# A change to a kernel

A Trainium2 kernel in raw Bass. Each change is traced through the code before it is run; then its result is given, and at the end why.

## The inputs

From the reference program:

~~~python
D_MODEL = 1024
BATCH = 1
SEQ = 256
DEPTH = 2
HEAD_DIM = 64
BLOCK = 128
LRU_WIDTH = D_MODEL // 2
LRU_BLOCKS = 8
LRU_BLOCK = LRU_WIDTH // LRU_BLOCKS
CONV_WIDTH = 4
LRU_C = 8.0
FOX_HEADS = (D_MODEL // 2) // HEAD_DIM
DIL_HEADS = (D_MODEL // 2) // HEAD_DIM
DIL_PATTERN = ((128, 1), (512, 4), (2048, 16))
SWA_Q_HEADS = (D_MODEL // 2) // HEAD_DIM
SWA_KV_HEADS = 2
SWA_WINDOW = 128
MEM_LEN = 256
XA_HEADS = 4
XA_HEAD_DIM = D_MODEL // XA_HEADS
D_FF = 4 * D_MODEL
ROPE_THETA = 10000.0
EPS = 1e-6
N_EVEN = (DEPTH + 1) // 2
N_ODD = DEPTH // 2
FOX_W = FOX_HEADS * HEAD_DIM
DIL_W = DIL_HEADS * HEAD_DIM
SWA_QW = SWA_Q_HEADS * HEAD_DIM
SWA_KW = SWA_KV_HEADS * HEAD_DIM
AB_IN = 2 * LRU_WIDTH + 3 * FOX_W + FOX_HEADS
AB_MIX = LRU_WIDTH + FOX_W
CD_IN = 3 * DIL_W + SWA_QW + 2 * SWA_KW
CD_MIX = DIL_W + SWA_QW
DEPTH_2 = 1
GRID_W = 64
N_Q_HEADS = 8
N_KV_HEADS = 2
ATTN_WIDTH = N_Q_HEADS * HEAD_DIM
KV_WIDTH = N_KV_HEADS * HEAD_DIM
Q_BLOCK = 128
DN_HEADS = 8
def setup_inputs(seed=0):
    out = dict(first_inputs(seed))
    for name, value in second_inputs(seed + 1).items():
        if name != "x":
            out[name + "_2"] = value
    return out
def setup_inputs(seed=0):
    import zlib
    import numpy as np
    out = dict(_drawn_inputs(seed))
    spreads = {}
    factors = {'lru_b_a': 8.0,
     'lru_b_i': 3.425,
     'cd_sink': 8.0,
     'xa_norm': 3.073,
     'b_ada_2': 5.005,
     'norm1_w_2': 3.358,
     'q_norm_w_2': 8.0,
     'k_norm_w_2': 8.0,
     'dn_norm_w_2': 7.719,
     'norm2_w_2': 3.332}
    for name, (base, spread) in spreads.items():
        noise = np.random.default_rng([zlib.crc32(name.encode()), seed]).standard_normal(out[name].shape)
        drawn = base * np.exp(spread * noise) if base else spread * noise
        out[name] = __import__('jax').numpy.asarray(drawn.astype(out[name].dtype))
    for name, factor in factors.items():
        out[name] = (out[name] * factor).astype(out[name].dtype)
    return out
~~~

## The kernel

This version passes the check below. Parts that the changes do not touch are left out, as marked.

~~~python
import math
from contextlib import ExitStack
import numpy as np
import concourse.bass as bass
from concourse import mybir
F32 = mybir.dt.float32
ALU = mybir.AluOpType
ACT = mybir.ActivationFunctionType
AX = mybir.AxisListType
P = 128
S = 256
D = 1024
DC = D // P
TT = S // P
# ... lines 15 to 17 left out
NE = 16
CAP = 2 * S // NE
EG = P // CAP
# ... lines 21 to 24 left out
UNIT = DC * 512
# ... lines 26 to 44 left out
def constants():
    c = np.zeros((P, NCON), np.float32)
    def put(name, a):
        at, n = CONS[name]
        a = np.asarray(a, np.float32).reshape(a.shape[0], -1)
        c[:a.shape[0], at:at + n] = a
    i = np.arange(P)
    put("ident", np.eye(P))
    put("ones", np.ones((P, P)))
    put("ehd", np.arange(16)[None, None, :] == 2 * np.arange(DC)[None, :, None] + (i // HD)[:, None, None])
    def rotation(width):
        m = np.zeros((P, P))
# ... lines 57 to 63 left out
    put("rot1", rotation(64))
    put("rot2", rotation(32))
    s, t = i[:, None], i[None, :]
    put("cum", np.stack([s <= t, s >= t], 1))
    pos = np.arange(S, dtype=np.float32)
    inv = np.float32(10000.0) ** (-np.arange(32, dtype=np.float32) / np.float32(32))
    ang = pos[None, :] * inv[i % 32][:, None]
    put("cos1", np.cos(ang))
    put("sin1", np.sin(ang))
    fr = np.float32(10000.0) ** (-(np.arange(16, dtype=np.float32) * np.float32(2.0) / np.float32(32)))
    where = np.where((i % 64 < 32)[:, None], np.floor(pos / 64)[None, :], (pos % 64)[None, :]).astype(np.float32)
    ang = where * fr[i % 16][:, None]
    put("cos2", np.cos(ang))
    put("sin2", np.sin(ang))
    q = np.arange(S)[:, None]
    k = np.arange(S)[None, :]
    d = q - k
    def blocks(m):
        return m.reshape(2, P, S).transpose(1, 0, 2)
    put("m_fox", blocks(np.where(d >= 0, 0.0, NEG)))
    times = ((d >= 0) & (d <= 128)).astype(int) + ((d >= 0) & (d % 4 == 0)) + ((d >= 0) & (d % 16 == 0))
# ... lines 85 to 91 stand in the diff
ADA_TURN = (2, 3, 4, 6, 7, 8)
ADA_DONE = (6, 8, 10, 14, 16, 16)
def dense_units(a):
    ada_units = {}
# ... lines 96 to 98 left out
    def matrix(w, n=D, c0=0):
        for c in range(c0, c0 + n, 512):
            unit(w, 0, D, c, min(512, c0 + n - c))
    matrix(a["ab_w_in"], 2560)
    matrix(a["ab_w_out"])
    for layer in range(2):
        if layer:
            matrix(a["cd_w_in"], 2048)
            unit(a["cd_w_kv"], 0, D, 0, 384)
            matrix(a["cd_w_out"])
        matrix(a["xa_w_kv"][layer], 2 * D)
        matrix(a["xa_w_q"][layer])
        matrix(a["xa_w_o"][layer])
        for i in range(8):
            unit(a["mlp_w_up"][layer], 0, D, 512 * i, 512)
            if i in ADA_AFTER:
                ada_units[len(units)] = len(ada_units)
                unit(a["w_ada_2"], 0, D, 512 * (len(ada_units) - 1), 512)
        for c in range(0, D, 512):
            for r in range(0, FF, D):
                unit(a["mlp_w_down"][layer], r, D, c, 512)
    for c0 in (1280, 768, 0):
        unit(a["w_in_2"], 0, D, c0, 512)
    unit(a["w_kv_2"], 0, D, 0, 384)
    for c0 in (1792, 2304):
        unit(a["w_in_2"], 0, D, c0, 512)
    gates_at = len(units)
    unit(a["w_in_2"], 0, D, 2848, 512)
    unit(a["w_in_2"], 0, D, 3360, 512)
    for c0 in (3872, 4384):
        unit(a["w_in_2"], 0, D, c0, 512)
    unit(a["w_attn_up_2"], 0, 512, 0, D)
    unit(a["w_dn_up_2"], 0, 512, 0, D)
    matrix(a["w_o_2"])
    return units, ada_units, gates_at
def program(nc, a, out, plan):
    ctx = ExitStack()
    with ctx:
        def sb(name, n):
            return ctx.enter_context(nc.sbuf_tensor(name, [P, n], F32))
        def sem(name):
            return ctx.enter_context(nc.semaphore(name))
        ring = sb("ring", SLOTS * UNIT)
# ... lines 142 to 148 stand in the diff
            if len(shape) == 2:
                return v.rearrange("p (a b) -> p a b", a=shape[0])
            if len(shape) == 3:
                return v.rearrange("p (a b c) -> p a b c", a=shape[0], b=shape[1])
# ... lines 153 to 156 left out
        def con(name, *shape):
            return view(cons, CONS[name][0], *(shape or (CONS[name][1],)))
        ident, ones, eps = con("ident"), con("ones"), con("eps")
        cum, neg = con("cum", 2, P), con("neg", 2, P)
        ehd = con("ehd", DC, 16)
        LATE = CONS["rot1"][0]
        w_f, w_ba, w_rt = view(small_w, 0, DC, 8), view(small_w, 64, DC, 32), view(small_w, 320, DC, NE)
        xT, hT, memT = view(xTt, 0, DC, S), view(hTt, 0, DC, S), view(side, 0, DC, S)
        qT, kT, vt, yT = (view(arena, 2048 * i, *((2, 1024) if i == 2 else (DC, S))) for i in range(4))
        pr2, pr, pT = view(arena, 8192, 4, 2, S), view(arena, 9216, 2, 2, S), view(arena, 10240, 2, 512)
        sq, epsm = view(arena, 8192, DC, S), view(more, 1152, P)
# ... lines 168 to 181 left out
        vh = [view(arena, 11264 + 512 * i, 4, P) for i in range(3)] + [view(more, 0, 4, P)]
        quarters = [more[:, S * i:S * (i + 1)] for i in range(4)]
# ... lines 184 to 186 left out
        cth, dzt = view(arena, 5120, 4, S), view(more, 0, 4, S)
# ... lines 188 to 198 left out
        d_vf, d_vs, d_v2 = view(more, 0, 2, 8, HD), view(arena, 7168, 2, 8, HD), view(arena, 8192, 2, 8, HD)
        osq = view(arena, 8192, 4, S)
        dnT = view(arena, 3072, 4, S)
        h2t, xe = (lru_w_, rtp), (view(hTt, 0, 4, 512), view(arena, 8192, 4, 512))
        rw = [more[0:NE, S * i:S * (i + 1)] for i in range(4)]
        Ph, Pq = view(arena, 10240, 2, 512), view(side, 1024, 2, 2 * P)
        tg, hg = view(side, 0, 2, S), view(side, 512, 2, S)
        hgT, yq, PGq = view(side, 1536, 2, 2, P), view(arena, 11264, 2, S), view(arena, 11776, 2, S)
        sat = [0]
        def small(*shape):
            v = view(sml, sat[0], *shape)
            sat[0] += math.prod(shape)
            return v
        hba, hbi, c4 = small(4), small(4), small(4)
        sp_t = [small(4) for _ in range(4)]
        nmx, den, es, mxr = small(2, 2), small(2, 2), small(2, 2), small(2, 2)
        csil, modc, g1s, g2s, wq8, hgt1 = small(8), small(48), small(8), small(8), small(1), small(8)
        beta, gl, gct, ekd = small(2, NE), small(2, NE), small(2, NE), small(2, NE)
        sp_a = [small(2, NE) for _ in range(4)]
        alog = small(NE)
# ... lines 219 to 224 stand in the diff
        NDENSE = len(units)
        NU = 6
        LSLOT, ASLOT, TSLOT, GSLOT, R0, R1 = ((GATES_AT - SLOTS + i) % SLOTS for i in range(SLOTS))
        slot_of = [u % SLOTS for u in range(GATES_AT)] + [R0, R1, R0, R1, R0, R1, LSLOT, R0]
        d_LT, d_AT, d_TT = (view(ring, i * UNIT, 2, 16, P) for i in (LSLOT, ASLOT, TSLOT))
        def last_in(slot, u):
            before = [v for v in range(u) if slot_of[v] == slot]
# ... lines 232 to 241 left out
        for e in range(NE):
            for j in range(NU):
                units.append((a["w_experts"][NU * e + j], D, 512))
                slot_of.append(ESLOT[(NU * e + j) % len(ESLOT)])
        nth = [slot_of[:u + 1].count(slot_of[u]) for u in range(len(units))]
        sga, sgd = view(ring, GSLOT * UNIT, DC, S), view(ring, GSLOT * UNIT + DC * S, DC, S)
        loaded = [sem(f"slot_loaded{i}") for i in range(SLOTS + 2)]
        filled = [sem(f"bank_filled{i}") for i in range(8)]
        freed = [sem(f"bank_freed{i}") for i in range(8)]
        small_w_in, filler_ready = sem("small_weights_loaded"), sem("filler_rows")
        small_in, late_in, lru_w_in = sem("small_loaded"), sem("constants_loaded"), sem("lru_w_loaded")
        x_in, mem_in, out_sent = sem("x_loaded"), sem("mem_loaded"), sem("out_sent")
        hs_ready = sem("h_scaled")
        vw_ready, vh_ready, vp_ready, v_ready = sem("value_weights_summed"), sem("memory_summed"), sem("value_copied"), sem("values")
        ws_ready, q_copied, q_ready = sem("weights_and_rows_summed"), sem("first_product_copied"), sem("quarters")
        norm_sq, h_ready = sem("norm_squares"), sem("h_ready")
        sum_ready, raw_ready = sem("squares_summed"), sem("raw_rows")
        mn_ready = sem("mem_normed")
        pads, uc_ready, gin_ready, gth_ready = sem("pads_zeroed"), sem("u_convolved"), sem("gelu_inner"), sem("gelu_tanh")
        hb_ready, ly_ready, la_ready = sem("half_biases"), sem("lru_exponent"), sem("lru_decay")
        lw_ready, lx_ready, lru_out = sem("lru_ratio"), sem("lru_root"), sem("lru_out")
        sp_abs, sp_exp, f_ready = sem("softplus_abs"), sem("softplus_exp"), sem("forget_cumulated")
        rot_ready = sem("rotated")
        mx_ready, p_ready, pn_ready, pt_ready = sem("row_max"), sem("probs_raw"), sem("probs_scaled"), sem("probs_turned")
        hid_ready = sem("mlp_squared")
        c_tanh, c_ready, ada_ready = sem("c_tanh"), sem("c_silu"), sem("modulation_rows_summed")
        cin_ready, cv_ready, cvt_ready, cvs_ready = sem("conv_in"), sem("convolved"), sem("conv_tanh"), sem("conv_silu")
        l2_sq, l2_ready = sem("head_squares"), sem("head_normed")
        ba_th, g_ready, gc_ready, gx_ready = sem("beta_tanh"), sem("log_decay"), sem("cumulated"), sem("decay_rate")
        dd_ready, dec_ready, er_ready = sem("decay_diff"), sem("decay_exp"), sem("decay_row_exp")
        kg_ready, kd_ready, ekd_ready, ekx_ready = sem("decayed_kq"), sem("decayed_k_rows"), sem("tile_decay"), sem("tile_exp")
# ... lines 273 to 278 stand in the diff
        dve_step, act_step = sem("dve_step"), sem("act_step")
        blocks_out, blocks_in, inv_out = sem("blocks_stored"), sem("blocks_loaded"), sem("inverses_stored")
        tc_in, tt_in, t64_in = sem("small_inverses_loaded"), sem("diagonals_loaded"), sem("wide_inverses_loaded")
        one_ready, tt_zero, t64_zero, solved = sem("identity"), sem("diagonals_zeroed"), sem("wide_zeroed"), sem("solved")
        inv_ready, s_zero = sem("head_roots_inverted"), sem("states_zeroed")
# ... lines 284 to 292 left out
        for _s, _h in STAGES:
            FIRST_HEAD[_s] = sum(HEADS[s] for s in FIRST_HEAD)
# ... lines 295 to 300 left out
        TOK = (slice(0, P), slice(P, S))
        FEAT = (slice(0, S), slice(S, 2 * S))
        product_done, down_unit, value_unit = {}, {}, {}
        def wide_sum(k):
            return wsum[2][:, k, :] if k < 3 else rs[:, :]
        NORMS = ("ab", "mem", "xa0", "mlp0", "cd", "xa1", "mlp1", "final", "n1", "n2")
        SUMMED = ("mem", "xa0", "mlp0", "cd", "xa1", "mlp1", "final")
        FOLDED = ("mlp0", "cd", "mlp1")
        def raw(k):
# ... lines 310 to 316 left out
        def copied(eng, *names):
            for name in names:
                b, _, use = fillings[name]
                eng.wait_ge(freed[b], use)
# ... lines 321 to 330 left out
        def _(pe):
            at, bank, hs = [0], [0], [0]
            def fill(name, b=None):
                if b is None:
                    b = bank[0]
                    bank[0] = (b + 1) % 4
                if taken[b]:
                    pe.wait_ge(freed[b], taken[b])
                taken[b] += 1
                fillings[name] = (b, None, taken[b])
                return pb[:, b, :]
            def mark(ins, name, complete=True, u=None):
                b, _, use = fillings[name]
                marks[b] += 1
                ins.then_inc(filled[b], 1)
                if complete:
                    fillings[name] = (b, marks[b], use)
                if u is not None:
                    unit_read[u] = (b, marks[b])
# ... lines 350 to 356 left out
            def mm(o, l, r, st, sp):
                return nc.tensor.matmul(o, l, r, start=st, stop=sp)
            def chunk_wait(signal):
                base = hs[0]
                hs[0] += 8
                return lambda k: pe.wait_ge(signal, base + k + 1)
            def columns(tag, rhs, kc=DC, ready=None, middle=None, banks=(None, None), order=None):
                w, u = take()
                nt = w.shape[2] // P
                for b in range(0, nt, 2):
                    ps = fill(f"{tag}{b // 2}", banks[b // 2])
                    for j in range(2):
                        for i, k in enumerate(order or range(kc)):
                            if ready is not None and b == 0 and j == 0:
                                ready(i)
                            last = mm(ps[:, j * S:(j + 1) * S], w[:, k, (b + j) * P:(b + j + 1) * P],
# ... lines 373 to 382 stand in the diff
                pe.wait_ge(sum_ready, SUMMED.index(tag) + 1)
                mark(mm(ps[:, 0:S], ones, squares_[:, 0, :], True, True), f"norm_{tag}")
            def rows(tag, lhs, w, u, c0, n):
                for t in range(TT):
# ... lines 387 to 390 left out
                    mark(last, f"{tag}{t}", u=u if t == TT - 1 else None)
            def twice(tag, w):
                for g in range(2):
                    ps = fill(f"{tag}{g}")
                    for k in range(DC):
                        last = mm(ps[:, 0:S], w[:, k, g * P:(g + 1) * P], hT[:, k, :], k == 0, k == DC - 1)
                    mark(last, f"{tag}{g}")
            def norm(tag, sq=sq):
                ps = fill(f"norm_{tag}")
                for c in range(DC):
                    pe.wait_ge(norm_sq, 8 * NORMS.index(tag) + c + 1)
                    last = mm(ps[:, 0:S], ones, sq[:, c, :], c == 0, c == DC - 1)
                mark(last, f"norm_{tag}")
            gate_unit = [None, None]
            def gates(n, part, parts, b=None):
# ... lines 406 to 410 left out
                for m in range(2 * DC * part // parts, 2 * DC * (part + 1) // parts):
                    j, k = divmod(m, DC)
                    c = 2 * (n % 2) + j
                    last = mm(ps[:, j * S:(j + 1) * S], w[:, k, c * P:(c + 1) * P], hT[:, k, :], k == 0, k == DC - 1)
# ... lines 415 to 573 left out
            def turn_gates(e):
                pe.wait_ge(PG_ready, e + 1)
                ps = fill(f"pg{e}", 2)
                for t in range(TT):
                    last = nc.tensor.transpose(ps[:, t * P:(t + 1) * P], Pq[:, e % 2, t * P:(t + 1) * P], ident)
                mark(last, f"pg{e}")
# ... lines 580 to 597 left out
            def combine(e):
                copied(pe, f"dn{e}", f"pg{e}")
                for c in range(2):
                    for q in range(4):
                        last = nc.tensor.matmul(pb[:, 4 + q, c * S:(c + 1) * S], yq[quad(q), e % 2, c * P:(c + 1) * P],
                                                PGq[quad(q), e % 2, :], start=e == 0 and c == 0, stop=e == NE - 1,
                                                skip_group_check=True)
# ... lines 605 to 611 left out
            ready = chunk_wait(h_ready)
# ... lines 613 to 640 left out
            def cross(layer):
                columns(f"xk{layer}_0_", raw, ready=lambda k: pe.wait_ge(mn_ready, 9 * layer + k + 1), banks=(5, 6))
# ... lines 643 to 670 left out
                ready = chunk_wait(h_ready)
# ... lines 672 to 689 left out
            def mlp(layer):
                raw_columns(f"up{layer}_0_", f"mlp{layer}")
                ready = chunk_wait(h_ready)
# ... lines 693 to 697 left out
                for i in range(8):
# ... lines 699 to 713 left out
                    for n in order:
# ... lines 715 to 717 left out
                        for k in range(4):
                            if side_ == 0 and n < 2 and k % 2 == 0:
                                pe.wait_ge(hid_ready, 16 * layer + 4 * g + 2 * n + k // 2 + 1)
                            last = nc.tensor.matmul(pq[j[0]][:, FEAT[j[1]]], rows_[l](k), cols_[r](k),
                                                    start=g == 0 and k == 0 and n < 4, stop=g == 3 and k == 3,
                                                    skip_group_check=True)
# ... lines 724 to 737 left out
            ready = chunk_wait(h_ready)
# ... lines 739 to 769 left out
            pe.wait_ge(sum_ready, SUMMED.index("final") + 1)
# ... lines 771 to 773 left out
            pe.wait_ge(norm_sq, 8 * NORMS.index("final") + 16)
# ... lines 775 to 777 left out
            ready = chunk_wait(h_ready)
# ... lines 779 to 951 left out
            for b in range(2):
                ps = [fill(f"do{e}{b}", (0, 6)[e] + b) for e in range(2)]
                for c in (2 * b, 2 * b + 1):
                    for t in range(TT):
# ... lines 956 to 958 left out
                            mm(o[e], (d_vf if t == 0 else d_vs)[:, e, 2 * c, :], d_AT[:, 0, 8 * e + 2 * c + t, :], True, False)
                        for e in range(2):
                            mm(o[e], (d_vf if t == 1 else d_vs)[:, e, 2 * c + 1, :], d_AT[:, 1, 8 * e + 2 * c + t, :], False, False)
                        for e in range(2):
# ... lines 963 to 968 stand in the diff
                ps = fill(f"au{b}")
                for j in range(2):
                    for k in range(4):
                        last = mm(ps[:, j * S:(j + 1) * S], w[:, k, (2 * b + j) * P:(2 * b + j + 1) * P], gaT[:, k, :], k == 0, k == 3)
# ... lines 973 to 975 left out
                if b == 1:
                    head_spread("on", range(2), rs[0:16, :], 3, 5)
            pe.wait_ge(dn_ready, 2)
            w, u = take()
            for b in range(4):
                ps = fill(f"du{b}")
                for j in range(2):
                    for k in range(4):
# ... lines 984 to 999 stand in the diff
                    for c in range(4):
                        last = nc.tensor.transpose(ps[:, c * P:(c + 1) * P], hT[:, 4 * i + c, t * P:(t + 1) * P], ident)
                    mark(last, f"h2_{t}{i}")
            pe.wait_ge(aff_ready, 1)
            ps = fill("affT")
# ... lines 1005 to 1019 stand in the diff
                                  Ph[:, t, g * P:(g + 1) * P], t == 0, t == 1)
# ... lines 1021 to 1035 stand in the diff
        def full(eng, name):
            b, m, _ = fillings[name]
            eng.wait_ge(filled[b], m)
            return pb[:, b, :], freed[b]
        def pairs(ps):
            return ps.rearrange("p (a b) -> p a b", a=2)
        def fours(ps):
            return ps.rearrange("p (a b) -> p a b", a=4)
        @block.sync
        def _(sp):
# ... lines 1046 to 1069 left out
            sp.dma_start(xT, a["xT"].rearrange("(c p) t -> p c t", p=P)).then_inc(x_in, 16)
# ... lines 1071 to 1097 left out
            for c in range(4):
                sp.wait_ge(fin_out, c + 1)
                sp.dma_start(out.rearrange("(c p) t -> p c t", p=P)[:, 2 * c:2 * c + 2, :],
                             xT[:, 2 * c:2 * c + 2, :]).then_inc(out_sent, 16)
            sp.wait_ge(out_sent, 64)
        @block.gpsimd
        def _(pool):
# ... lines 1105 to 1108 left out
            for c in range(DC):
                nc.gpsimd.tensor_scalar(raw(c), memT[:, c, :], col("mem_norm1", c), None, ALU.mult).then_inc(mn_ready, 1)
# ... lines 1111 to 1144 left out
        def _(act):
            def fn(o, i, f, **kw):
                return nc.scalar.activation(o, i, f, **kw)
            steps = [0]
            def link(ins):
                steps[0] += 1
                ins.then_inc(act_step, 1)
                act.wait_ge(act_step, steps[0])
            def copy(name, dst, src=lambda ps: ps, scale=1.0):
                ps, free = full(act, name)
                fn(dst, src(ps), ACT.Copy, scale=scale).then_inc(free, 1)
            def squares(src, names=None, signal=None, base=0, dst=sq):
                for c in range(DC):
                    if names is not None:
                        copied(act, names[c])
                    if signal is not None:
                        act.wait_ge(signal, base + c + 1)
                    fn(dst[:, c, :], src[:, c, :], ACT.Square).then_inc(norm_sq, 1)
            def pair_squares(tag):
                for i in range(4):
                    copied(act, f"{tag}{i // 2}_{i % 2}")
                    fn(sq[:, 2 * i:2 * i + 2, :], xT[:, 2 * i:2 * i + 2, :], ACT.Square).then_inc(norm_sq, 2)
            def root(tag):
                ps, free = full(act, f"norm_{tag}")
                fn(rt[:, :], ps[:, 0:S], ACT.Sqrt, scale=1.0 / D, bias=eps).then_inc(free, 1)
                if tag in ("xa0", "cd", "xa1"):
                    fn(warm, eps, ACT.Exp)
            shifted = [0]
            def shift(at):
                for c in range(DC):
                    shifted[0] += 1
                    act.wait_ge(hs_ready, shifted[0])
                    fn(hT[:, c, :], hT[:, c, :], ACT.Identity, bias=modc[:, at + c:at + c + 1]).then_inc(h_ready, 1)
# ... lines 1178 to 1180 left out
            def gates(n):
                ps, free = full(act, f"sg{n // 2}_{n % 2}")
                dst = (sga, sgd)[n // 4]
                fn(dst[:, 2 * (n % 4):2 * (n % 4) + 2, :], pairs(ps), ACT.Tanh, scale=0.5).then_inc(free, 1)
# ... lines 1185 to 1240 left out
            fn(sp_t[1], sp_t[0], ACT.Exp, scale=-1.0).then_inc(sp_exp, 1)
            fn(csil, col("c", 0, 8), ACT.Tanh, scale=0.5).then_inc(c_tanh, 1)
# ... lines 1243 to 1246 left out
            fn(fz[1], fz[0], ACT.Exp, scale=-1.0).then_inc(sp_exp, 1)
# ... lines 1248 to 1250 left out
            for c in range(4):
                ps, free = full(act, f"lr{c}")
                fn(l_r[:, c, :], ps[:, 0:S], ACT.Tanh, scale=0.5, bias=hba[:, c:c + 1])
                fn(l_i[:, c, :], ps[:, S:2 * S], ACT.Tanh, scale=0.5, bias=hbi[:, c:c + 1]).then_inc(free, 1)
            copy("ab_q0", qT[:, 0:2, :], pairs, 0.125)
            act.wait_ge(gin_ready, 1)
            fn(l_g, l_g, ACT.Tanh, scale=math.sqrt(2.0 / math.pi)).then_inc(gth_ready, 1)
# ... lines 1258 to 1262 left out
            fn(l_r, l_r, ACT.Sqrt, scale=0.5).then_inc(lx_ready, 1)
# ... lines 1264 to 1268 left out
            def mem_squares(i):
                if i in (1, 2):
                    act.wait_ge(mem_in, 16)
                    c = 4 * i - 4
                    fn(hT[:, c:c + 4, :], memT[:, c:c + 4, :], ACT.Square).then_inc(norm_sq, 4)
            paired(FOX, lambda c: yT[:, 4 + c, :], mem_squares)
            def cross(layer, added):
# ... lines 1276 to 1283 left out
                for i in range(2):
                    b, m = product_done["value", layer, i, 0]
                    act.wait_ge(filled[b], m)
                    fn(vt[:, 0, 512 * i:512 * i + S], pb[:, b, 0:S], ACT.Copy).then_inc(vp_ready, 1)
# ... lines 1288 to 1290 left out
            def mlp(layer):
# ... lines 1292 to 1296 left out
                for i in range(2):
# ... lines 1298 to 1303 left out
                    for c in FINISHED[4 * i:4 * i + 4]:
                        copied(act, f"dn{layer}_{c // 4}_{c % 4}")
                        if layer == 0:
                            fn(sq[:, c, :], xT[:, c, :], ACT.Square).then_inc(norm_sq, 1)
                        else:
                            fn(sq[:, c, :], xT[:, c, :], ACT.Square)
                            fn(raw(c), xT[:, c, :], ACT.Square, scale=col("final_norm", c)).then_inc(norm_sq, 2)
# ... lines 1311 to 1327 left out
            fn(rt[:, :], ps[:, 0:S], ACT.Sqrt, scale=1.0 / D, bias=eps2).then_inc(free, 1)
            ps, free = full(act, "norm_final")
            fn(raw(1), ps[:, 0:S], ACT.Sqrt, scale=1.0 / D, bias=eps).then_inc(free, 1)
# ... lines 1331 to 1333 left out
            def head_root(tag, dst, scale):
                ps, free = full(act, f"{tag}_sum")
                fn(dst, ps[0:16, 0:S], ACT.Sqrt, scale=scale, bias=eps[0:16, :]).then_inc(free, 1)
            def silu_tanh(g):
                act.wait_ge(cv_ready, 4 * (g + 1))
                fn(cth, cv[:, (4, 0, 8)[g]:(4, 0, 8)[g] + 4, :], ACT.Tanh, scale=0.5).then_inc(cvt_ready, 1)
            ps, _ = full(act, "ba")
            fn(beta, ps[:, 0:64].rearrange("p (t n) -> p t n", t=2)[:, :, 0:NE], ACT.Tanh, scale=0.5).then_inc(ba_th, 1)
# ... lines 1342 to 1345 left out
            fn(sp_a[1], sp_a[0], ACT.Exp, scale=-1.0).then_inc(sp_exp, 1)
            fn(alog, col("a_log", 0, NE), ACT.Exp).then_inc(sp_exp, 1)
# ... lines 1348 to 1368 left out
            fn(ekd, ekd, ACT.Exp).then_inc(ekx_ready, 1)
            for t in range(TT):
                copy(f"av{t}", gv[:, t, :], lambda ps: ps[:, 0:P])
            for h in range(8):
# ... lines 1373 to 1376 left out
                fn(two, two, ACT.Exp).then_inc(dec_ready, 1)
# ... lines 1378 to 1382 left out
                if h in (5, 7):
                    i = h // 2 - 2
                    ps, _ = full(act, f"dz{i}")
                    fn(dzt[:, 2 * i:2 * i + 2, :], pairs(ps), ACT.Tanh, scale=0.5).then_inc(dzt_ready, 1)
# ... lines 1387 to 1392 left out
            for t in range(TT):
                copy(f"tok0{t}", ktok[:, t, :])
            for t in range(TT):
                copy(f"tok1{t}", vtok[:, t, :], scale=0.5)
# ... lines 1397 to 1415 left out
                for e in range(2):
                    copy(f"do{e}{b}", d_o[half(e), 2 * b:2 * b + 2, :], lambda ps: pairs(ps[half(e), :]))
            for r in range(2):
                copied(act, f"do0{r}", f"do1{r}")
# ... lines 1420 to 1445 stand in the diff
        def _(dve):
            V = nc.vector
            steps = [0]
            def link(ins):
                steps[0] += 1
                ins.then_inc(dve_step, 1)
                dve.wait_ge(dve_step, steps[0])
            def invert(tag):
                copied(dve, f"norm_{tag}")
                link(V.reciprocal(rs[:, :], rt[:, :]))
            def by_rstd(n):
                return rs[:, :].unsqueeze(1).broadcast_to([P, n, S])
            def norm(tag, gain, dst=None, signal=None):
                invert(tag)
                for c in range(DC):
                    V.scalar_tensor_tensor((hT if dst is None else dst)[:, c, :], xT[:, c, :], gain(c), rs[:, :],
                                           ALU.mult, ALU.mult).then_inc(h_ready if signal is None else signal, 1)
            def shifted_norm(tag, gain):
                invert(tag)
                for c in range(DC):
                    V.scalar_tensor_tensor(hT[:, c, :], xT[:, c, :], gain[:, c:c + 1], rs[:, :], ALU.mult, ALU.mult
                                           ).then_inc(hs_ready, 1)
            def add(tag, gain=None):
                for i in range(4):
                    name = f"{tag}{i // 2}_{i % 2}"
                    ps, free = full(dve, name)
                    V.tensor_tensor(xT[:, 2 * i:2 * i + 2, :], xT[:, 2 * i:2 * i + 2, :], pairs(ps), ALU.add).then_inc(free, 1)
                    if gain is not None:
                        copied(dve, name)
                        for c in (2 * i, 2 * i + 1):
                            V.tensor_scalar(raw(c), xT[:, c, :], gain(c), None, ALU.mult).then_inc(raw_ready, 1)
            def sum_pairs(tag):
                base = 8 * NORMS.index(tag)
                for i in range(1, 4):
                    dve.wait_ge(norm_sq, base + 2 * i + 2)
                    link(V.tensor_tensor(sq[:, 0:2, :], sq[:, 0:2, :], sq[:, 2 * i:2 * i + 2, :], ALU.add))
                V.tensor_tensor(sq[:, 0, :], sq[:, 0, :], sq[:, 1, :], ALU.add).then_inc(sum_ready, 1)
# ... lines 1483 to 1494 left out
            def paired(items, more_=None):
                for item in items:
                    stage, p = item
                    for e in range(2):
                        n = first(item) + e
                        ps, free = full(dve, f"s{n}")
                        for qb in range(2):
                            nk = P if qb == 0 else S
                            start = col("sink", 2 * p + e) if stage == "swa" else NEG
                            ins = V.tensor_tensor_reduce(
                                out=pr2[:, n % 4, qb, 0:nk], in0=ps[:, qb * S:qb * S + nk],
                                in1=con(CAUSAL[stage], 2, S)[:, qb, 0:nk],
                                scale=1.0, scalar=start, op0=ALU.add, op1=ALU.max, accum_out=mxr[:, e, qb:qb + 1])
                        ins.then_inc(free, 1)
                        copied(dve, f"s{n}")
                        V.tensor_scalar(nmx[:, e, :], mxr[:, e, :], -1.0, None, ALU.mult).then_inc(mx_ready, 1)
# ... lines 1511 to 1523 left out
            def attention(stage, between=None):
                h0, heads = FIRST_HEAD[stage], HEADS[stage]
                def row_max(h):
                    n = h0 + h
                    ps, free = full(dve, f"s{n}")
                    V.tensor_reduce(nmx[:, n % 2, :], pairs(ps), AX.X, ALU.max, negate=True).then_inc(mx_ready, 1)
                def scale(h):
# ... lines 1531 to 1600 left out
            def sum_memory():
                dve.wait_ge(norm_sq, 8 * NORMS.index("mem") + 8)
                link(V.tensor_tensor(hT[:, 0:4, :], hT[:, 0:4, :], hT[:, 4:8, :], ALU.add))
                link(V.tensor_tensor(hT[:, 0:2, :], hT[:, 0:2, :], hT[:, 2:4, :], ALU.add))
                V.tensor_tensor(hT[:, 0, :], hT[:, 0, :], hT[:, 1, :], ALU.add).then_inc(sum_ready, 1)
            paired(FOX, sum_memory)
            invert("mem")
            for c in range(DC):
                V.scalar_tensor_tensor(raw(c), memT[:, c, :], col("mem_norm0", c), rs[:, :], ALU.mult, ALU.mult).then_inc(mn_ready, 1)
# ... lines 1610 to 1621 left out
            def prepare_values(layer, i):
                u, base = value_unit[layer, i], 4 * (2 * layer + i)
# ... lines 1624 to 1631 left out
                def summed(j):
                    dve.wait_ge(vw_ready, base + j)
# ... lines 1634 to 1687 left out
            def modulated(i):
                ps, free = full(dve, f"ada{i}")
                V.tensor_tensor(modc[:, 4 * i:4 * i + 4], ps[:, 0:4], col("b_ada", 4 * i, 4), ALU.add).then_inc(free, 1)
            def mlp(layer, gain=None):
# ... lines 1692 to 1721 left out
                for at, c in enumerate(FINISHED):
# ... lines 1723 to 1727 left out
                    V.tensor_tensor(xT[:, c, :], xT[:, c, :], ps[:, 0:S], ALU.add).then_inc(free, 1)
                    if gain is not None:
                        copied(dve, name)
                        V.tensor_scalar(raw(c), xT[:, c, :], gain(c), None, ALU.mult).then_inc(raw_ready, 1)
# ... lines 1732 to 1787 left out
            def add_both(at):
                c = FINISHED[at]
                dve.wait_ge(norm_sq, 8 * NORMS.index("final") + 2 * at + 2)
# ... lines 1791 to 1796 left out
            def add_square(at):
                c = FINISHED[at]
                dve.wait_ge(norm_sq, 8 * NORMS.index("cd") + at + 1)
# ... lines 1800 to 1830 left out
            for c in range(DC):
                V.scalar_tensor_tensor(hT[:, c, :], xT[:, c, :], gg[:, c:c + 1], rs[:, :], ALU.mult, ALU.mult).then_inc(hs_ready, 1)
# ... lines 1833 to 1835 left out
            dve.wait_ge(hs_ready, 8)
# ... lines 1837 to 1852 left out
            def head_inverse(tag, dst, src_):
                copied(dve, f"{tag}_sum")
                V.reciprocal(dst, src_).then_inc(inv_ready, 1)
# ... lines 1856 to 1968 left out
            def by_beta(v, e):
                return v[:, e, :, :].rearrange("p c d -> p (c d)").unsqueeze(2).broadcast_to([P, 8, HD])
# ... lines 1971 to 1978 left out
                                          ps.rearrange("p (c d x) -> p c d x", d=2, x=HD)[:, :, d, :], ALU.subtract)
                ins.then_inc(free, 1)
            for e in range(2):
                ps, free = full(dve, f"vm{e}")
# ... lines 1983 to 1988 stand in the diff
                o = d_o[:, 2 * r:2 * r + 2, :]
                V.scalar_tensor_tensor(o, o, col("dn_norm"), pairs(ps), ALU.mult, ALU.mult).then_inc(free, 1)
                copied(dve, f"on{r}")
                V.scalar_tensor_tensor(dnT[:, 2 * r:2 * r + 2, :], o, 0.5, dz[:, 2 * r:2 * r + 2, :],
                                       ALU.mult, ALU.mult).then_inc(dn_ready, 1)
            for tag, dst in (("au", sga), ("du", sgd)):
                for b in range(4):
# ... lines 1996 to 2000 left out
                    if tag == "du":
                        copied(dve, f"du{b}", f"au{b}")
                        V.tensor_tensor(sga[:, 2 * b:2 * b + 2, :], sga[:, 2 * b:2 * b + 2, :], z, ALU.add).then_inc(mg_ready, 1)
            for i in range(4):
                ps, free = full(dve, f"wo{i // 2}_{i % 2}")
                for j in range(2):
                    c = 2 * i + j
# ... lines 2008 to 2018 stand in the diff
            ins.then_inc(aff_ready, 1)
            ps, free = full(dve, "affT")
            V.tensor_copy(rw[0], ps[0:NE, 0:S]).then_inc(free, 1)
            copied(dve, "affT")
            for r in range(CAP // 8):
                now = rw[0] if r == 0 else rw[1]
                link(V.max(top8[0:NE, :], now))
# ... lines 2026 to 2043 stand in the diff
                                aff[:, :, e:e + 1].unsqueeze(3).broadcast_to([P, TT, 4, CAP]), ALU.mult).then_inc(PG_ready, 1)
# ... lines 2045 to 2051 stand in the diff
                V.scalar_tensor_tensor(tg[:, e % 2, :], tg[:, e % 2, :], 1.0, ps[:, 0:S], ALU.add, ALU.mult).then_inc(eg_ready, 1)
                dve.wait_ge(eg_ready, e + 1)
                V.scalar_tensor_tensor(hg[:, e % 2, :], tg[:, e % 2, :], 0.5, ps[:, S:2 * S],
                                       ALU.mult, ALU.mult).then_inc(hg_ready, 1)
                dve.wait_ge(hg_ready, e + 1)
                V.nop().then_inc(free, 1)
                if e + 2 < NE:
                    gated(e + 2)
            for i in range(4):
                ps, _ = full(dve, f"sum{i}")
                for j in range(2):
                    c = 2 * i + j
                    ins = V.scalar_tensor_tensor(xT[:, c, :], ps[:, j * S:(j + 1) * S], modc[:, 40 + c:41 + c], xT[:, c, :],
                                                 ALU.mult, ALU.add)
                ins.then_inc(fin_out, 1)
def kernel(**inputs):
    import concourse.bacc as bacc
    from concourse.bass_utils import run_bass_kernel_spmd
    a = {k: np.asarray(v) for k, v in inputs.items()}
    def as_cols(v):
        return v.reshape(-1, P).T
    def spread(v):
        return np.broadcast_to(v.reshape(1, -1), (P, v.size))
    packed = {
# ... lines 2076 to 2083 left out
        "q_norm": as_cols(np.tile(a["q_norm_w_2"].ravel(), 2)), "k_norm": as_cols(np.tile(a["k_norm_w_2"].ravel(), 2)),
        "dn_norm": as_cols(np.tile(a["dn_norm_w_2"].ravel(), 2)),
        "fox_b": as_cols(np.concatenate([a["fox_b_f"].ravel(), np.zeros(P - 8, np.float32)])),
        "sink": spread(a["cd_sink"]), "a_log": spread(a["a_log_2"]), "dt_bias": spread(a["dt_bias_2"]),
    }
    lru_w = np.zeros((P, 8, P), np.float32)
# ... lines 2090 to 2095 left out
    def grouped(w):
        return np.concatenate([w[:, 0:64], w[:, 0:64], w[:, 64:128], w[:, 64:128], w[:, 128:256]], axis=1)
    arrays = {
        "xT": np.ascontiguousarray(a["x"][0].T), "memT": np.ascontiguousarray(a["mem"][0].T),
        "cols": np.ascontiguousarray(np.concatenate([packed[n] for n in COLS], axis=1)),
# ... lines 2101 to 2129 left out
~~~

## The check

Each version is built for the chip and then run in the instruction-level simulator with its race detector on. The run must end, and the outputs must be finite and agree with the reference within bounds. A version can fail by a data race, a semaphore race, a deadlock, NaN or inf, wrong values, a read of memory that it has not written, or a refusal by the build. The simulator fills memory that was never written with NaN and refuses most reads of bytes that still belong to an earlier tile.

## Change 1, to the kernel above

~~~diff
--- before.py
+++ after.py
@@ -85,7 +85,7 @@
     put("m_dil", blocks(np.where(times > 0, np.log(np.maximum(times, 1)), NEG)))
     put("m_swa", blocks(np.where((d >= 0) & (d <= 127), 0.0, NEG)))
     put("neg", np.stack([np.where(s <= t, 0.0, NEG), np.where(s >= t, 0.0, NEG)], 1))
-    put("slot", np.broadcast_to(np.arange(CAP), (P, CAP)))
+    put("slot", np.broadcast_to(np.arange(1, CAP + 1), (P, CAP)))
     put("eps", np.full((P, 1), EPS))
     return c
 ADA_AFTER = (0, 1, 2, 4, 5, 6)
@@ -142,7 +142,7 @@
         xTt, hTt, side = sb("xT", DC * S), sb("hT", DC * S), sb("side", 2080)
         cols, cons, small_w = sb("cols", NCOL), sb("cons", NCON), sb("small_w", 64 + 256 + 128)
         arena, lru_w_, rtp = sb("arena", 13104), sb("lru_w", 1024), sb("root_pairs", 1024)
-        more, rt, rs, sml = sb("more", 1280), sb("root", S), sb("rstd", S), sb("sml", 760)
+        more, rt, rs, sml = sb("more", 1280), sb("root", S), sb("rstd", S), sb("sml", 820)
         pb = ctx.enter_context(nc.psum_tensor("pb", [P, 8, 512], F32))
         def view(t, at, *shape):
             v = t[:, at:at + math.prod(shape)]
@@ -219,6 +219,7 @@
         betaF, betaS = small(2, 4, 2), small(2, 4, 2)
         aff, selc, raff = small(2, NE), small(2, NE), small(2)
         top8, warm, eps2, gg, spare = small(8), small(1), small(1), small(8), small(4)
+        shifts_rt, logits, root_tok, rstd_tok = small(NE), small(2, NE), small(2), small(2)
         units = [(a["w_dense"][u], *size) for u, size in enumerate(plan[0])]
         ada_units = plan[1]
         GATES_AT = plan[2]
@@ -273,6 +274,7 @@
         dn_ready, dzt_ready = sem("delta_gated"), sem("dz_tanh")
         mg_ready = sem("merged")
         rt_mx, rt_e, aff_ready = sem("router_max"), sem("router_exp"), sem("affinity")
+        rt_root = sem("token_root")
         sel_ready, P_ready, PG_ready = sem("selection"), sem("one_hot"), sem("one_hot_gated")
         eth_ready, eg_ready, hg_ready = sem("expert_tanh"), sem("expert_gate"), sem("expert_hidden")
         fin_out = sem("result_chunks")
@@ -373,10 +375,10 @@
                                       rhs(k) if callable(rhs) else rhs[:, k, :], i == 0, i == kc - 1)
                     mark(last, f"{tag}{b // 2}", u=u if b + 2 >= nt else None)
                     if b == 0 and middle is not None:
-                        norm_of_sum(middle)
+                        middle()
             def raw_columns(tag, norm_tag):
                 base = 8 * FOLDED.index(norm_tag)
-                columns(tag, raw, ready=lambda i: pe.wait_ge(raw_ready, base + i + 1), middle=norm_tag,
+                columns(tag, raw, ready=lambda i: pe.wait_ge(raw_ready, base + i + 1), middle=lambda: norm_of_sum(norm_tag),
                         order=FINISHED if norm_tag == "cd" else None)
             def norm_of_sum(tag, squares_=sq, b=None):
                 ps = fill(f"norm_{tag}", b)
@@ -963,6 +965,11 @@
                             end[e] = mm(o[e], d_S[:, e, 2 * c + d2, :], d_qg[:, 2 * c + d2, :], False, True)
                 for e in range(2):
                     mark(end[e], f"do{e}{b}")
+            pe.wait_ge(hs_ready, 1)
+            ps = fill("shifts_rt", 4)
+            for k in range(DC):
+                last = mm(ps[:, 0:NE], modc[:, 24 + k:25 + k].broadcast_to([P, P]), w_rt[:, k, :], k == 0, k == DC - 1)
+            mark(last, "shifts_rt")
             copied(pe, *outs("gqa"))
             w, u = take()
             for b in range(4):
@@ -984,16 +991,23 @@
                         last = mm(ps[:, j * S:(j + 1) * S], w[:, k, (2 * b + j) * P:(2 * b + j + 1) * P], dnT[:, k, :], k == 0, k == 3)
                 mark(last, f"du{b}", u=u if b == 3 else None)
             columns("wo0_", sga, ready=lambda k: pe.wait_ge(mg_ready, k // 2 + 1))
-            columns("wo1_", sga)
-            norm("n2")
             ready = chunk_wait(h_ready)
-            ps = fill("router")
-            for k in range(DC):
-                ready(k)
-                for t in range(TT):
-                    last = nc.tensor.matmul(ps[:, 16 * t:16 * t + 16], hT[:, k, t * P:(t + 1) * P], w_rt[:, k, :],
-                                            start=k == 0 and t == 0, stop=k == DC - 1, skip_group_check=True)
-            mark(last, "router")
+            def route(chunks):
+                if chunks[0] == 0:
+                    fill("router", 4)
+                for k in chunks:
+                    ready(k)
+                    for t in range(TT):
+                        nc.tensor.matmul(pb[:, 4, 16 * t:16 * t + 16], hT[:, k, TOK[t]], w_rt[:, k, :],
+                                         start=k == 0 and t == 0, stop=k == DC - 1, skip_group_check=True)
+                    pe.wait_ge(norm_sq, 8 * NORMS.index("n2") + k + 1)
+                    for t in range(TT):
+                        last = nc.tensor.matmul(pb[:, 4, 32 + t:33 + t], sq[:, k, TOK[t]], ones[:, 0:1],
+                                                start=False, stop=k == DC - 1, skip_group_check=True)
+                if chunks[-1] == DC - 1:
+                    mark(last, "router")
+            columns("wo1_", sga, middle=lambda: route(range(0, 4)))
+            route(range(4, 8))
             for t in range(TT):
                 for i in range(2):
                     ps = fill(f"h2_{t}{i}")
@@ -1005,15 +1019,19 @@
             for t in range(TT):
                 last = nc.tensor.transpose(ps[0:NE, t * P:(t + 1) * P], aff[:, t, :], ident)
             mark(last, "affT")
+            for q in range(4):
+                fill(f"sum{q}", 4 + q)
+            for i in range(20):
+                nc.tensor.matmul(pb[:, 7, 0:P], ident, ident, start=True, stop=True)
             pe.wait_ge(sel_ready, 1)
             ps = fill("selT")
             for t in range(TT):
                 last = nc.tensor.transpose(ps[:, 16 * t:16 * t + 16], rw[2][:, t * P:(t + 1) * P], ident[0:NE, 0:NE])
             mark(last, "selT")
-            pe.wait_ge(P_ready, 1)
             copied(pe, "h2_00", "h2_01", "h2_10", "h2_11")
             def gather(g, i, b=None):
                 ps = fill(f"xe{g}{i}", b)
+                pe.wait_ge(P_ready, 1 if g == 0 else 2)
                 for c in range(4):
                     for t in range(TT):
                         last = mm(ps[:, c * P:(c + 1) * P], h2t[t][:, (4 * i + c) * P:(4 * i + c + 1) * P],
@@ -1021,15 +1039,13 @@
                 mark(last, f"xe{g}{i}")
             gather(0, 0)
             gather(0, 1)
-            for q in range(4):
-                fill(f"sum{q}", 4 + q)
             for e in range(NE):
-                turn_gates(e)
                 if e % EG == 0:
                     copied(pe, f"xe{e // EG}0", f"xe{e // EG}1")
                 gate_up(e)
                 if e < 6:
                     gather(1 + e // 2, e % 2, 2)
+                turn_gates(e)
                 turn_hidden(e)
                 down(e)
                 combine(e)
@@ -1420,26 +1436,30 @@
                 head_squares(osq[:, 2 * r:2 * r + 2, :], d_o[:, 2 * r:2 * r + 2, :])
             head_root("on", rt[0:16, :], 1.0 / HD)
             squares(xT, residual("wo"))
-            root("n2")
-            shift(24)
+            ps, _ = full(act, "router")
+            fn(root_tok, ps[:, 32:34], ACT.Sqrt, scale=1.0 / D, bias=eps).then_inc(rt_root, 1)
             fn(warm, eps, ACT.Exp)
             act.wait_ge(rt_mx, 1)
-            ps, free = full(act, "router")
             for t in range(TT):
-                ins = fn(aff[:, t, :], ps[:, NE * t:NE * t + NE], ACT.Exp, bias=nmx[:, 0, t:t + 1],
+                ins = fn(aff[:, t, :], logits[:, t, :], ACT.Exp, bias=nmx[:, 0, t:t + 1],
                          accum_out=raff[:, t:t + 1])
-            ins.then_inc(free, 1)
+            ins.then_inc(rt_e, 1)
             for t in range(TT):
                 for i in range(2):
-                    copy(f"h2_{t}{i}", h2t[t][:, 512 * i:512 * (i + 1)])
-            copy("xe00", xe[0][:, :, 0:P], fours)
+                    copy(f"h2_{t}{i}", h2t[t][:, 512 * i:512 * (i + 1)], scale=rstd_tok[:, t:t + 1])
+            def gathered(g, i):
+                ps, free = full(act, f"xe{g}{i}")
+                for c in range(4):
+                    k = 4 * i + c
+                    ins = fn(xe[i][:, c, g * P:(g + 1) * P], ps[:, c * P:(c + 1) * P], ACT.Identity, bias=modc[:, 24 + k:25 + k])
+                ins.then_inc(free, 1)
+            gathered(0, 0)
             for e in range(NE):
-                copy(f"pg{e}", PGq[:, e % 2, :], lambda ps: ps[:, 0:S])
                 ps, _ = full(act, f"gu{e}")
                 fn(tg[:, e % 2, :], ps[:, 0:S], ACT.Tanh, scale=0.5).then_inc(eth_ready, 1)
                 if e < 6:
-                    g, i = 1 + e // 2, e % 2
-                    copy(f"xe{g}{i}", xe[i][:, :, g * P:(g + 1) * P], fours)
+                    gathered(1 + e // 2, e % 2)
+                copy(f"pg{e}", PGq[:, e % 2, :], lambda ps: ps[:, 0:S])
                 copy(f"ht{e}", hgT[:, e % 2, :, :], lambda ps: ps[:, 0:S].rearrange("p (c n) -> p c n", c=2))
                 copy(f"dn{e}", yq[:, e % 2, :], lambda ps: ps[:, 0:S])
         @block.vector
@@ -1983,6 +2003,9 @@
                 V.tensor_tensor(d_vs[:, e, :, :], eights(ps), by_beta(betaS, e), ALU.mult).then_inc(free, 1)
             V.scalar_tensor_tensor(g2s, modc[:, 32:40], 1.0, col("norm2", 0, 8), ALU.add, ALU.mult)
             link(V.tensor_scalar(hgt1, modc[:, 16:24], 0.5, None, ALU.mult))
+            ps, free = full(dve, "shifts_rt")
+            V.tensor_copy(shifts_rt, ps[:, 0:NE]).then_inc(free, 1)
+            copied(dve, "shifts_rt")
             head_inverse("on", rs[0:16, :], rt[0:16, :])
             for r in range(2):
                 ps, free = full(dve, f"on{r}")
@@ -2008,11 +2031,19 @@
                     ins = V.scalar_tensor_tensor(xT[:, c, :], ps[:, j * S:(j + 1) * S], hgt1[:, c:c + 1], xT[:, c, :],
                                                  ALU.mult, ALU.add)
                 ins.then_inc(free, 1)
-            shifted_norm("n2", g2s)
-            ps, _ = full(dve, "router")
-            V.tensor_reduce(nmx[:, 0, :], ps[:, 0:32].rearrange("p (t n) -> p t n", t=2), AX.X, ALU.max,
-                            negate=True).then_inc(rt_mx, 1)
+                copied(dve, f"wo{i // 2}_{i % 2}")
+                for c in (2 * i, 2 * i + 1):
+                    V.tensor_scalar(hT[:, c, :], xT[:, c, :], g2s[:, c:c + 1], None, ALU.mult).then_inc(h_ready, 1)
+            dve.wait_ge(rt_root, 1)
+            link(V.reciprocal(rstd_tok, root_tok))
+            ps, free = full(dve, "router")
+            for t in range(TT):
+                ins = V.scalar_tensor_tensor(logits[:, t, :], ps[:, NE * t:NE * t + NE], rstd_tok[:, t:t + 1], shifts_rt,
+                                             ALU.mult, ALU.add)
+            ins.then_inc(free, 1)
             copied(dve, "router")
+            V.tensor_reduce(nmx[:, 0, :], logits, AX.X, ALU.max, negate=True).then_inc(rt_mx, 1)
+            dve.wait_ge(rt_e, 1)
             link(V.reciprocal(raff, raff))
             for t in range(TT):
                 ins = V.tensor_scalar(aff[:, t, :], aff[:, t, :], raff[:, t:t + 1], None, ALU.mult)
@@ -2026,18 +2057,15 @@
                 link(V.match_replace(rw[1], top8[0:NE, :], now, -1.0))
             link(V.tensor_tensor(rw[3], rw[1], rw[0], ALU.not_equal))
             link(V.tensor_tensor_scan(rw[2], rw[3], rw[3], 0.0, ALU.add, ALU.max))
-            link(V.tensor_tensor(rw[2], rw[2], rw[3], ALU.mult))
-            V.tensor_scalar(rw[2], rw[2], -1.0, None, ALU.add).then_inc(sel_ready, 1)
+            V.tensor_tensor(rw[2], rw[2], rw[3], ALU.mult).then_inc(sel_ready, 1)
             ps, free = full(dve, "selT")
             V.tensor_copy(selc, ps[:, 0:32].rearrange("p (t n) -> p t n", t=2)).then_inc(free, 1)
             copied(dve, "selT")
-            def by_slot(v):
-                return v.unsqueeze(2).broadcast_to([P, NE, CAP])
-            for t in range(TT):
-                ins = V.tensor_tensor(Ph[:, t, :].rearrange("p (e r) -> p e r", e=NE),
-                                      con("slot").unsqueeze(1).broadcast_to([P, NE, CAP]), by_slot(selc[:, t, :]), ALU.is_equal)
-            ins.then_inc(P_ready, 1)
-            dve.wait_ge(P_ready, 1)
+            for e0, n in ((0, EG), (EG, NE - EG)):
+                V.tensor_tensor(Ph[:, :, e0 * CAP:(e0 + n) * CAP].rearrange("p t (e r) -> p t e r", e=n),
+                                con("slot").unsqueeze(1).unsqueeze(1).broadcast_to([P, TT, n, CAP]),
+                                selc[:, :, e0:e0 + n].unsqueeze(3).broadcast_to([P, TT, n, CAP]), ALU.is_equal).then_inc(P_ready, 1)
+            dve.wait_ge(P_ready, 2)
             def gated(e):
                 V.tensor_tensor(Pq[:, e % 2, :].rearrange("p (t q r) -> p t q r", t=TT, q=4),
                                 Ph[:, :, e * CAP:(e + 1) * CAP].unsqueeze(2).broadcast_to([P, TT, 4, CAP]),
@@ -2045,7 +2073,9 @@
             gated(0)
             gated(1)
             ps, free = full(dve, "xe01")
-            V.tensor_copy(xe[1][:, :, 0:P], fours(ps)).then_inc(free, 1)
+            for c in range(4):
+                ins = V.tensor_scalar(xe[1][:, c, 0:P], ps[:, c * P:(c + 1) * P], modc[:, 28 + c:29 + c], None, ALU.add)
+            ins.then_inc(free, 1)
             for e in range(NE):
                 dve.wait_ge(eth_ready, e + 1)
                 ps, free = full(dve, f"gu{e}")
~~~

### Trace

1. The hunks in order.
 - `slot` becomes 1..32.
 - `sml` goes from 760 to 820 words.
 - New smalls: `shifts_rt`, `logits`, `root_tok`, `rstd_tok`. New semaphore: `rt_root`.
 - `columns` calls `middle()`.
 - PE gains `shifts_rt` in bank 4, then `route` (router in bank 4, columns 0..33) in place of `norm("n2")` and the old router.
 - PE fills `sum0..3` (banks 4 to 7) earlier and issues 20 dummy matmuls into bank 7. The `P_ready` wait moves into `gather`.
 - In the expert loop `turn_gates(e)` moves from before `gate_up(e)` to after the gather.
 - ACT drops `root`/`shift`, takes the token root, scales the h2 copies, adds the shift in `gathered`, and copies `pg` later.
 - DVE copies `shifts_rt`, writes hT unnormalised, and forms the logits. It drops the -1, regroups the two writes of `Ph` by experts, each with its own `P_ready` increment, and adds the shift in `xe01`.

2. Space. New words are 16 + 32 + 2 + 2 = 52, against 60 added to `sml`. This closes.

3. `middle`. The visible caller `raw_columns` now passes `lambda: norm_of_sum(norm_tag)`, and `columns` calls it at b == 0, as before. A left-out direct caller cannot be judged.

4. `shifts_rt`. Each product is `modc[:, 24+k]` broadcast as the stationary operand against `w_rt[:, k, :]`, so every output row m gets sum over p of modc times w. That is the shift's contribution to the logits. PE waits `hs_ready` ≥ 1; that increment comes from the n1 modulation on DVE, which follows the writing of modc in that queue. DVE copies PSUM to SBUF and increments `free`, then `copied` waits on it. Later reads of `shifts_rt` on DVE are covered.

5. Router accumulation. `fill("router", 4)` waits for the freeing of `shifts_rt`. Only k=0, t=0 starts a group, which clears the written-bits of the whole 2 KiB bank on all four quadrants. The first write to columns 16..31, then to 32 and 33, finds clear bits and overwrites; k=1..7 add. This matches the `first_mm` rule on the Trainium skill's PSUM page. The sum of squares lands per token, as `root_tok` needs.

6. Could `route(range(0, 4))` inside wo1 hang? Chunks 0..3 need `wo0_0` and `wo0_1`, already marked. DVE adds those, `copied`, then writes hT with `h_ready`; ACT squares them for `norm_sq` 73..76. Neither needs wo1_1. The last trip, k=7, needs wo1_1, marked before `route(range(4, 8))`. No cycle.

7. Is bank 4 read by ACT and DVE at once? ACT reads columns 32:34 and increments `rt_root`; DVE waits `rt_root` ≥ 1 before reading. DVE then frees the bank, and `copied` orders the `logits` read. ACT waits `rt_mx`, which follows the linked `rstd_tok` and the logits, so the Exp and the scaled h2 copies read written data. DVE waits `rt_e` before `raff`. All ordered.

8. Values. hT is x·g2s; the transposed rows take rstd per token, which is a partition there; the shift joins after the gather, where features are partitions. Each slot receives one token, so the shift is added exactly once. The scan times mask gives 1..32 for selected tokens and 0 otherwise, which agrees with `slot` from 1.

9. Dummy matmuls. They write identity into bank 7, columns 0..127, after `fill("sum3", 7)`. At e=0, c=0, q=3 `combine` has `start=True` over all 128 partitions and overwrites columns 0..255; c=1 finds clear bits. Nothing reads the identity.

10. `P_ready` split. The first DVE write covers columns 0..127 (EG=4, CAP=32), which is what gather(0, ·) reads after `P_ready` ≥ 1. Gathers 1..3 wait for 2. Closed by those waits.

11. Bank 2 in the expert loop. PE order is gather then pg for e < 6; ACT now copies `gathered` then pg. Each fill waits for the preceding copy, so the orders agree.

12. The moved `turn_gates(e)` reads `Pq[:, e % 2, ...]`. Who may overwrite that half? `gated(e + 2)` writes `Pq[:, e % 2, :]`, and its printed body is one `V.tensor_tensor` with `.then_inc(PG_ready, 1)` and no wait. What does DVE wait for before it in trip e? `eth_ready` ≥ e+1, the filling of `gu{e}`, then its own `eg_ready` and `hg_ready`. `eth_ready` comes from ACT's tanh, which also needs only `gu{e}`.

13. In the old order `turn_gates(e)` was issued before `gate_up(e)`. Matmuls complete in program order, so `gu{e}` filled implied that the transposes had read Pq. In the new order `gu{e}` is marked first; then comes a gather, which can wait on bank 2, then the transposes.
 Trip e=0: DVE reaches `gated(2)` and writes Pq half 0 once `gu0` is done and tg/hg are computed. PE may still be in gather(1, 0) or before `turn_gates(0)`. A middle trip, e=7, has no gather, but `turn_gates(7)` still sits after `gu7`, and `gated(9)` writes half 1. The last such trip is e=13 with `gated(15)`.

14. Does any other wait supply the order? `pe.wait_ge(PG_ready, e + 1)` guards only write before read. `pg{e}` is awaited by ACT's copy and PE's `combine`; DVE's loop never waits for it. PE's `turn_hidden(e)` follows the transposes, but DVE does not wait for its result. The whole DVE loop body is printed, so no hidden wait sits there. The question stays open: PE's read of Pq and DVE's overwrite are unordered.

15. Weighing. The other regions close: router bank 4 by `rt_root` and `freed[4]`, the Ph halves by `P_ready`, the sums by `start` at e=0. The fault left is a write-after-read race on `Pq` from e=0 to e=13, unordered on every schedule whatever the timing. A race detector would be expected to flag it first, at `gated(2)` against `turn_gates(0)`. Were the timing unlucky, wrong gates would follow, but the race report comes earlier.

Verdict before the run: it fails with a data race (chance of passing: 6 in 100).

### Result

The version failed with a data race.

~~~text
RaceCondition: Single-core race (core 0)
READ(side) without proper synchronization with prior op WRITE(side) which is DVE instruction #1277, but this READ is only synchronized with DVE instructions through #1274.
Prior Instruction I-9805 : DVE TensorTensor out=[dt.float32@side_set+1024:[[2080, 128], [1, 256]]] in=[dt.float32@arena_set+10304:[[13104, 128], [512, 2], [0, 4], [1, 32]], dt.float32@sml_set+431:[[820, 128], [16, 2], [0, 4], [0, 32]]] op=AluOpType.mult  update:S[one_hot_gated]++1
Current Instruction I-4576 :  PE Matmult wait:S[bank_freed2]>=53 out=[dt.float32@pb_set+1024:[[4096, 128], [1, 128]]] in=[dt.float32@cons_set+129:[[3745, 128], [1, 128]], dt.float32@side_set+1024:[[2080, 128], [1, 128]]] start_tensor_calc=True stop_tensor_calc=True is_transpose=True tile_size=(128, 128) tile_position=(0, 0) 
~~~

## Trying a fix

Steps 12 to 14 found it. The WRITE, DVE instruction #1277, is `gated(2)`: `arena` offset 10304 is `Ph` plus 64, and `side` offset 1024 is half 0 of `Pq`. The READ, waiting `bank_freed2` ≥ 53, is a transpose of `turn_gates(0)`. `gated(e + 2)` must wait for `pg{e}`.

~~~diff
--- before.py
+++ after.py
@@ -2087,4 +2087,5 @@
                 V.nop().then_inc(free, 1)
                 if e + 2 < NE:
+                    full(dve, f"pg{e}")
                     gated(e + 2)
             for i in range(4):
~~~

The mark of `pg{e}` sits on the last transpose, so DVE overwrites the half of `Pq` only after both reads, and the new PE order stays. No deadlock is expected: `turn_gates(e)` needs `gated(e)`, issued two trips earlier, and bank 2 freed by ACT, which needs nothing from `gated(e + 2)`. Later increments of `filled[2]` are PE's own, in order. What remains is a fault in the expert loop or in the values that the race hid. Chance of passing: 88 in 100.

The patched version passed the check.

The run confirms that the wait on `pg{e}` removes the reported race and brings no deadlock or wrong values in the simulator; the patched version was not run on a chip. "issued two trips earlier" holds from e = 2 on: `gated(0)` and `gated(1)` stand before the loop. The patch cures the fault; the overlap of `gated(e + 2)` with `turn_gates(e)` that it ends was the race itself. `turn_gates(e)` back before `gate_up(e)` would also mend it, but only with ACT's copy of `pg{e}` back before `gathered`: otherwise the next gather waits for bank 2, which ACT frees only after that gather. That would undo the move.

## Why change 1 failed

An overwrite needs a wait that covers the last reader on another engine; this rule comes from the code and the message. Before the change the wait on `gu{e}` covered it, since matmuls complete in program order (the Trainium skill's TensorE page) and the transposes were issued first. The skill's architecture page says engines meet only through semaphores, so a chip can read expert 2's gates for expert 0.

The trace in hindsight. The forecast was right. Steps 12 to 14 decided it. Step 15 named the very pair, `gated(2)` against `turn_gates(0)`; the message shows the overwrite executed before the read. Step 3's direct callers of `columns` and step 4's claim that the `hs_ready` increment follows the writing of modc rest partly on left-out lines. The patched version keeps those lines and ran clean, which settles both doubts for the simulator.

To carry over. When a reader of a reused buffer is moved behind the product whose completion the writer waits for, check that the writer still waits on that reader, or on something ordered after it, before it refills those bytes.
